# A change to a kernel

A Trainium2 kernel in raw Bass. Each change is traced through the code before it is run; then its result is given, and at the end why.

## The inputs

From the reference program:

~~~python
D_MODEL = 1024
BATCH = 1
SEQ = 512
DEPTH = 2
GRID_W = 64
CTX_LEN = 256
MIX_WIDTH = D_MODEL
NA_HEADS = 6
NA_HEAD_DIM = 64
NA_WIDTH = NA_HEADS * NA_HEAD_DIM
NA_WIN_H = 8
NA_WIN_W = 16
NA_QBLOCK = 16
NA_STRIP = NA_QBLOCK + NA_WIN_W
DIFF_HEADS = 4
DIFF_QK_DIM = 48
DIFF_V_DIM = 2 * DIFF_QK_DIM
DIFF_WIDTH = DIFF_HEADS * DIFF_V_DIM
DIFF_QBLOCK = 128
ROPE_BASE = 10000.0
CONV_WIDTH = MIX_WIDTH - NA_WIDTH - DIFF_WIDTH
CONV_TAPS = 31
COL_SPLITS = (NA_WIDTH, NA_WIDTH, DIFF_WIDTH, DIFF_WIDTH,
              NA_WIDTH, NA_WIDTH, DIFF_WIDTH, DIFF_WIDTH,
              CONV_WIDTH, CONV_WIDTH, CONV_WIDTH)
IN_COLS = 4 * NA_WIDTH + 4 * DIFF_WIDTH + 3 * CONV_WIDTH
EPS = 1e-6
NEG_INF = -1e30
CHUNK = 64
NORM_EPS = 1e-6
FFN_HALF = 0.5
D_FF = 2816
A_HEAD_DIM = 64
A_WIDTH = D_MODEL // 2
A_HEADS = A_WIDTH // A_HEAD_DIM
W_LORA = 64
A_LORA = 64
G_LORA = 128
GN_EPS = 64e-5
A_PROJ = 3 * A_WIDTH + W_LORA + A_LORA + G_LORA
B_WIDTH = D_MODEL // 2
B_BLOCKS = 8
def setup_inputs(seed=0):
    out = dict(first_inputs(seed))
    for name, value in second_inputs(seed + 1).items():
        if name != "x":
            out[name + "_2"] = value
    return out
def setup_inputs(seed=0):
    import zlib
    import numpy as np
    out = dict(_drawn_inputs(seed))
    spreads = {}
    factors = {'na_rpb': 8.0,
     'diff_lq1': 3.847,
     'diff_lk1': 3.18,
     'conv_b': 3.907,
     'conv_ln_b': 6.978,
     'l0_k_k_2': 34.151,
     'l0_k_a_2': 4.872,
     'l0_lnx_b_2': 5.23,
     'l0_gate_a_b_2': 8.0,
     'l0_gate_x_b_2': 8.0,
     'l0_ffn2_post_g_2': 3.397,
     'l1_ffn1_post_g_2': 3.596,
     'l1_ffn2_pre_g_2': 3.256,
     'l1_ffn2_post_g_2': 4.622,
     'l1_mix_post_g_2': 3.031}
    for name, (base, spread) in spreads.items():
        noise = np.random.default_rng([zlib.crc32(name.encode()), seed]).standard_normal(out[name].shape)
        drawn = base * np.exp(spread * noise) if base else spread * noise
        out[name] = __import__('jax').numpy.asarray(drawn.astype(out[name].dtype))
    for name, factor in factors.items():
        out[name] = (out[name] * factor).astype(out[name].dtype)
    return out
~~~

## The kernel

This version passes the check below. Parts that the changes do not touch are left out, as marked.

~~~python
import math
from contextlib import ExitStack
import numpy as np
import concourse.bass as bass
from concourse import mybir
P = 128
D = 1024
DT = D // P
T = 512
TC = 256
TA = T + TC
DEPTH = 2
# ... lines 13 to 16 left out
DF_HEADS, DF_QK = 4, 48
# ... lines 18 to 21 left out
PAD = TAPS // 2
# ... lines 23 to 27 left out
A_W = 512
RW_HEADS = 8
HD = 64
CH = 128
NCH = T // CH
LEVELS = [1, 2, 4, 8, 16, 32, 64]
SB_HEADS = 16
EPS = 1e-6
GN_EPS = 64e-5
# ... lines 37 to 43 left out
def column_table():
# ... lines 45 to 51 left out
        names += [(f + "_pre", 8), (f + "_post", 8)]
    names += [("mu", 14), ("w0", 4), ("a0", 4), ("k_k", 4), ("k_a", 4), ("r_k", 4), ("lnx_g", 4),
              ("lnx_b", 4), ("rconv_w", 16), ("rconv_b", 4), ("ga_b", 4), ("gx_b", 4), ("lam", 4)]
    at, out = 0, {}
    for name, n in names:
        out[name] = (at, n)
        at += n
    return out, at
# ... lines 60 to 66 stand in the diff
def weight_order():
    def groups(l, gs, ctx):
        for g in gs:
            for m in range(4 if g in (2, 6, 7) else 3):
                yield (f"w_in{l}", IN_PIECE[g][m], True)
    for l in range(DEPTH):
        if l == 0:
            for c in range(24):
                yield (f"w_mod{l}", c, False)
        yield from groups(l, NA_GROUPS, l == 0)
        yield from groups(l, LATE_GROUPS, l == 0)
        if l == 0:
            for c in range(24):
                yield ("w_mod1", c, False)
        for c in range(16):
            yield (f"w_out{l}", c, True)
    for name in ("l0_ffn1", "mix0", "l0_ffn2", "l1_ffn1", "mix1", "l1_ffn2"):
        if name == "mix0":
            for c in range(22):
                yield ("l0_w_in", c, True)
            for c in range(8):
                yield ("l0_w_out", c, True)
# ... lines 89 to 105 left out
class Engine:
    def __init__(self, sem):
        self.sem, self.count, self.items, self.reached = sem, 0, [], {}
    def wait(self, after):
        for tok in after:
            if tok is None:
                continue
            sem, value = tok
            if self.reached.get(id(sem), 0) < value:
                self.reached[id(sem)] = value
                self.items.append(lambda e, s=sem, v=value: e.wait_ge(s, v))
    def do(self, fn, after=(), signal=True):
        self.wait(after)
        if signal:
            self.count += 1
            self.items.append(lambda e: fn(e).then_inc(self.sem, 1))
            return (self.sem, self.count)
        self.items.append(fn)
        return None
# ... lines 125 to 127 left out
    def dma(self, out, in_, queue, after=()):
        self.wait(after)
        queue[1] += 16
        s = queue[0]
        self.items.append(lambda e: e.dma_start(out, in_).then_inc(s, 16))
        return (s, queue[1])
# ... lines 134 to 138 left out
        self.buffers, self.n, self.left = buffers, 0, [()] * len(buffers)
    def take(self):
        held = 0
        while self.left[self.n % len(self.buffers)] is None:
            self.n += 1
            held += 1
            assert held < len(self.buffers), "every buffer is held"
        i = self.n % len(self.buffers)
        self.n += 1
        free, self.left[i] = self.left[i], None
        return i, self.buffers[i], list(free)
    def leave(self, i, *tokens):
        self.left[i] = tokens
    def free(self):
        return self.left[self.n % len(self.buffers)] is not None
def build(nc, ins, out_dram, upto=None, probe_dram=None):
# ... lines 155 to 158 left out
    ADD, SUB, MUL, MAX, MIN = ALU.add, ALU.subtract, ALU.mult, ALU.max, ALU.min
    ctx = ExitStack()
    with ctx:
# ... lines 162 to 171 left out
        h_at = nc.sbuf_base
# ... lines 173 to 176 left out
        banks = Ring([pairs[i // 2][:, 512 * (i % 2):512 * (i % 2) + 512] for i in range(8)])
        pe, dve, act, pool, sp = (Engine(sem(n)) for n in ("s_pe", "s_dve", "s_act", "s_pool", "s_sp"))
        raws, splits = Ring(raw_sb), Ring(split_sb)
        raw_q = [[sem(f"s_raw{i}"), 0] for i in range(N_RAW)]
        const_q, par_q, x_q, out_q, gate_q, lora_q, level_q = (
            [sem(n), 0] for n in ("s_const", "s_par", "s_x", "s_out", "s_gate", "s_lora", "s_levels"))
        rpb_q = [[sem(f"s_rpb{i}"), 0] for i in range(2)]
        def C(name, rows=P):
            at, n = CONSTS[name]
            return const[0:rows, at:at + n]
        def col(name, i=0, n=1, rows=P, base=0):
            at = COLUMNS[name][0] + i
            return par[base:base + rows, at:at + n]
        ident, ones, head_ones = C("ident"), C("ones"), C("head_ones")
        class Area:
            made = 0
            def __init__(self, at=None, size=WORK):
                self.at = work_at if at is None else at
                self.end = (h_at + 4 * 2 * DT * TA) if at is not None and at < work_at else work_at + 4 * WORK
            def take(self, *shape, dtype=f32):
                Area.made += 1
                t = nc.alloc_sbuf_tensor_at(f"area{Area.made}", [P, *shape], dtype, offset=self.at)
                self.at += 4 * int(np.prod(shape))
                self.at += -self.at % 32
                assert self.at <= self.end, (self.at - self.end) / 4
                return t[tuple(slice(None) for _ in range(len(shape) + 1))]
# ... lines 203 to 205 left out
        def fence():
            ends = [e.last for e in (pe, dve, act, pool)]
            for e in (dve, act, pool):
                e.wait(ends)
            return ends
# ... lines 211 to 214 left out
        for e in (dve, act, pool, pe):
            e.wait(loaded)
        order = list(weight_order())
        at = {"dma": 0, "split": 0, "use": 0}
# ... lines 219 to 250 left out
        def mm(out, lhsT, rhs, first, last, after=(), signal=None):
            signal = last if signal is None else signal
            return pe.do(lambda e: e.matmul(out, lhsT, rhs, start=first, stop=last, skip_group_check=True),
                         after, signal)
        def mm3(out, w_hi, w_lo, z_hi, z_lo, first, last, after=(), signal=None):
# ... lines 256 to 262 left out
        def tt(e, out, a, b, op, after=()):
            return e.do(lambda g: g.tensor_tensor(out, a, b, op), after)
        def ts(e, out, a, s1, op0, s2=None, op1=None, after=()):
            if op1 is None:
                return e.do(lambda g: g.tensor_scalar(out, a, s1, None, op0), after)
            return e.do(lambda g: g.tensor_scalar(out, a, s1, s2, op0, op1), after)
        def stt(out, a, s, b, op0, op1, after=()):
            return dve.do(lambda g: g.scalar_tensor_tensor(out, a, s, b, op0, op1), after)
        def copy(e, out, a, after=()):
            if e is act:
                return act.do(lambda g: g.activation(out, a, ACT.Copy), after)
            return e.do(lambda g: g.tensor_copy(out, a), after)
        def fn(out, a, f, after=(), scale=1.0, bias=None, accum=None):
            kw = {}
            if bias is not None:
                kw["bias"] = bias
            if accum is not None:
                kw["accum_out"] = accum
            return act.do(lambda g: g.activation(out, a, f, scale=scale, **kw), after)
        def memset(e, out, v, after=()):
            return e.do(lambda g: g.memset(out, v), after)
        def recip(out, a, after=()):
            return dve.do(lambda g: g.reciprocal(out, a), after)
# ... lines 286 to 296 left out
        def mean_square(tiles, n, ring, after, rows=P):
# ... lines 298 to 305 left out
        def rstd_of(out, i, bank, t_mm, n, n_feat, after=(), rows=P, eps=0):
            eps_ap = const[0:rows, CONSTS["eps"][0] + eps:CONSTS["eps"][0] + eps + 1]
            t = fn(out, bank[0:rows, 0:n], ACT.Sqrt, after=[t_mm] + list(after), scale=1.0 / n_feat, bias=eps_ap)
            banks.leave(i, t)
            return recip(out, out, after=[t])
# ... lines 311 to 383 left out
        def split_into(hi, lo, src, after, e_hi=None, e_lo=None):
            t_hi = copy(e_hi or act, hi, src, after=after)
            return [t_hi, tt(e_lo or pool, lo, src, hi.bitcast(f32), SUB, after=[t_hi] + list(after))]
        def project_out(names_of, k_tiles, total, y, sq, after, add=False, last=True):
# ... lines 388 to 425 left out
        def transpose(out, in_, after=(), signal=False):
            k = in_.shape[0]
            return pe.do(lambda e: e.transpose(out, in_, ident[0:k, 0:k]), after, signal)
        def modulation(l, area, filler=None):
# ... lines 430 to 551 left out
        def late_stage(l, total, area, mix, h, h_ready, mod_area):
# ... lines 553 to 627 left out
            def fill(n):
                for _ in range(n):
                    next(taps, None)
# ... lines 631 to 682 left out
            for (c0, c1) in spans(total):
# ... lines 684 to 686 left out
                for m in range(2):
                    tm = mm(bank[:, 0:w], ones, y[:, m, at_:at_ + w], m == 0, m == 1, after=[dve.last] + free)
# ... lines 689 to 695 left out
                for m in range(2):
                    yy = y[:, m, at_:at_ + w]
                    t1 = stt(yy, yy, col(f"ln_g{l}", m), rs[:, 0:w], MUL, MUL, after=[t])
                    t1 = fn(yy, yy, ACT.Silu, after=[t1], bias=col(f"ln_b{l}", m))
                    tt(dve, mix[:, 7 + m, c0:c1], yy, mix[:, 7 + m, c0:c1], MUL, after=[t1])
        def first_layer(l, total, x_toks):
# ... lines 702 to 717 left out
            ends = fence()
            h_area = Area(h_at)
# ... lines 720 to 727 left out
            sq = Ring([area.take(T) for _ in range(2)])
# ... lines 729 to 737 left out
        def ffn(name, f, x_toks):
            ends = fence()
# ... lines 740 to 745 left out
            hi, lo = h
            ends = fence()
# ... lines 748 to 750 left out
            sq = Ring([area.take(T) for _ in range(2)])
            for half in range(2):
                gate = {}
                def consume(m, c0, c1, b, t):
# ... lines 755 to 759 left out
                    r, sg_t, t1 = gate.pop(j)
                    k, a_t, free = act_r.take()
# ... lines 762 to 764 left out
                    t_lo = tt(dve, a_lo[:, j, :], a_t, a_hi[:, j, :].bitcast(f32), SUB, after=[t_hi] + a_free)
# ... lines 766 to 769 left out
                sums = project_out(lambda m: [(name + f"_w_out{half}", 2 * m, FFN_K[0]),
                                              (name + f"_w_out{half}", 2 * m + 1, FFN_K[1])],
                                   [(a_hi[:, k, :], a_lo[:, k, :]) for k in range(n_half)], T, y, sq, [dve.last],
                                   add=(half == 1), last=(half == 1))
            return add_normed(T, lambda j, s: half_g[:, f, j:j + 1], y, sums, Area(mark))
        def even_mixer(x_toks):
            ends = fence()
            h, h_ready = norm(T, lambda j, s: col("l0_mix_pre", j), None, x_toks, ends, Area())
            fence()
            area = Area()
            pa = area.take(14, T + 1)
            mixed = area.take(8, T)
            z = memset(pool, pa[:, :, 0:1], 0.0)
            at_rw = area.at
            tmp = Ring([area.take(T) for _ in range(2)])
            def into_pa(base):
                def go(m, c0, c1, b, t):
                    i = base + m
                    t = copy(act, pa[:, i, 1:T + 1], b, after=[t])
                    r, d, free = tmp.take()
                    t1 = tt(pool, d, pa[:, i, 0:T], pa[:, i, 1:T + 1], SUB, after=[t, z] + free)
                    t2 = stt(pa[:, i, 1:T + 1], d, col("mu", i), pa[:, i, 1:T + 1], MUL, ADD, after=[t1])
                    tmp.leave(r, t2)
                    return t
                return go
            names = [("l0_w_in", c) for c in range(22)]
            project(names[:14], P, h, h_ready, T, into_pa(0))
# ... lines 797 to 806 stand in the diff
            t = fn(c8[:, 0:4], c8[:, 0:4], ACT.Exp, after=[t], scale=-1.0)
            t = fn(c8[:, 0:4], c8[:, 0:4], ACT.Ln, after=[t], bias=ones[:, 0:1])
# ... lines 809 to 921 stand in the diff
            k_area = pa[:, 4:8, 1:T + 1]
# ... lines 923 to 967 stand in the diff
                        b0 = 64 * g
                        t = mm(bank[:, n * P:(n + 1) * P], ar[b0:b0 + 64, 0, n, cs], b_t[b0:b0 + 64, n, cs],
                               True, True, after=free)
                    xs, xts = x_m[:, 4 * g:4 * g + 4, :], xt_m[:, 4 * g:4 * g + 4, :]
# ... lines 972 to 1065 stand in the diff
                banks.leave(i, t)
            ends = fence()
            return out_of_mixer("l0_w_out", mixed, ends, "l0_mix_post", Area(at_rw))
        def out_of_mixer(w_name, z, ends, gain, area):
            h_area = Area(h_at)
            z_hi, z_lo = h_area.take(8, T, dtype=f32r), h_area.take(8, T, dtype=f32r)
            y = h_area.take(DT, T)
            t_in = []
            for k in range(8):
                t_in += split_into(z_hi[:, k, :], z_lo[:, k, :], z[:, k, :], ends, e_lo=dve if k % 2 else pool)
            sq = Ring([area.take(T) for _ in range(2)])
            sums = project_out(lambda m: [(w_name, m, 8)], [(z_hi[:, k, :], z_lo[:, k, :]) for k in range(8)],
                               T, y, sq, t_in)
            return add_normed(T, lambda j, s: col(gain, j), y, sums, area)
        def stick_breaking(x_toks):
            ends = fence()
            h, h_ready = norm(T, lambda j, s: col("l1_mix_pre", j), None, x_toks, ends, Area())
            fence()
            area = Area()
# ... lines 1085 to 1087 left out
            project(names[:16], P, h, h_ready, T, lambda m, c0, c1, b, t:
                    ts(dve, qk[:, m, :], b, HD ** -0.5 if m < 8 else 1.0, MUL, after=[t]))
            project(names[16:], P, h, h_ready, T, to_tokens(v, P, T, vt))
            ready = [act.last, dve.last, pe.last]
            for e in (act, dve, pool):
                e.wait(ready)
# ... lines 1094 to 1101 left out
            def block(tiles, j):
                i, at_ = at_j[j]
# ... lines 1104 to 1108 left out
            def scores(h):
                b0, tile = 64 * (h % 2), h // 2
# ... lines 1111 to 1153 left out
            def values(h):
                i_a, at_t, t_at = heads.pop(h)
                b0 = 64 * (h % 2)
# ... lines 1157 to 1170 left out
            ends = fence()
# ... lines 1172 to 1184 left out
        sp.wait([done])
# ... lines 1186 to 1201 left out
def constants():
    f = np.float32
    out = np.zeros((P, N_CONST), f)
    def put(name, v):
        at, n = CONSTS[name]
        out[:v.shape[0], at:at + n] = v
# ... lines 1208 to 1212 left out
    half = 24
    for b in range(0, 96, half):
# ... lines 1215 to 1217 left out
    put("rot", rot)
    put("half", (np.arange(96) >= DF_QK).astype(f)[:, None])
    put("eps", np.tile(np.array([[EPS, GN_EPS]], f), (P, 1)))
    t = np.arange(T)
    inv = (f(10000.0) ** (-np.arange(0, 24, 2, dtype=f) / f(24))).astype(f)
    cs, sn = np.zeros((96, T), f), np.zeros((96, T), f)
    for q in range(2):
        for part, pos in ((0, t // GRID_W), (1, t % GRID_W)):
            ang = (pos.astype(f)[None, :] * inv[:, None]).astype(f)
            for hh in range(2):
                o = q * 48 + part * 24 + hh * 12
                cs[o:o + 12], sn[o:o + 12] = np.cos(ang), np.sin(ang)
    put("cos", cs)
    put("sin", sn)
    qc = GRID_W - 1 - np.arange(P) % GRID_W
    st = np.clip(qc - WIN_W // 2, 0, GRID_W - WIN_W)
    kc = np.arange(GRID_W)
    ok = (kc[None, :] >= st[:, None]) & (kc[None, :] < st[:, None] + WIN_W)
# ... lines 1236 to 1242 stand in the diff
    return out
def level_mask(n):
    i, j = np.arange(P)[:, None] // n, np.arange(P)[None, :] // n
    m = ((i % 2 == 1) & (j == i - 1)).astype(np.float32)
    return m, m.T
def lay_out(inp):
    f = np.float32
    I = {k: np.asarray(v) for k, v in inp.items()}
# ... lines 1251 to 1254 left out
    def put(name, v, rows=P):
        at, n = COLUMNS[name]
        par[:v.shape[0], at:at + n] = v
    def cols(v):
        return v.reshape(-1, P).T
    for l in range(DEPTH):
        put(f"b_mod{l}", cols(I["b_mod"][l]))
        put(f"g_pre{l}", cols(I["g_pre"][l]))
        put(f"g_post{l}", cols(I["g_post"][l]))
        put(f"subln{l}", I["diff_subln_g"][l][:, None])
        put(f"conv_w{l}", I["conv_w"][l].reshape(TAPS, 2, P).transpose(2, 1, 0).reshape(P, 2 * TAPS))
# ... lines 1266 to 1273 left out
        for g, at in IN_PIECE.items():
# ... lines 1275 to 1296 left out
        for half in range(2):
# ... lines 1298 to 1322 left out
    at = 0
# ... lines 1324 to 1328 left out
def kernel(**inputs):
# ... lines 1330 to 1333 left out
    ins = {n: nc.dram_tensor(f"in_{n}", a.shape, mybir.dt.float32, kind="ExternalInput").ap()
# ... lines 1335 to 1341 left out
~~~

## The check

Each version is built for the chip and then run in the instruction-level simulator with its race detector on. The run must end, and the outputs must be finite and agree with the reference within bounds. A version can fail by a data race, a semaphore race, a deadlock, NaN or inf, wrong values, a read of memory that it has not written, or a refusal by the build. The simulator fills memory that was never written with NaN and refuses most reads of bytes that still belong to an earlier tile.

## Change 1, to the kernel above

~~~diff
--- before.py
+++ after.py
@@ -60,7 +60,7 @@
 COLUMNS, N_COLUMNS = column_table()
 CONSTS, N_CONST = {}, 0
 for _name, _n in (("ident", 128), ("ones", 128), ("head_ones", 128), ("rot", 96), ("half", 1), ("eps", 2),
-                  ("cos", 512), ("sin", 512), ("na_mask", 64), ("upper", 256), ("lower", 128),
+                  ("cos", 512), ("sin", 512), ("na_mask", 64), ("upper", 256), ("pick", 128),
                   ("suffix", 128), ("minus", 128), ("turn", 128)):
     CONSTS[_name] = (N_CONST, _n)
     N_CONST += _n
@@ -797,10 +797,23 @@
             project(names[14:], P, h, h_ready, T,
                     lambda m, c0, c1, b, t: copy(act if m % 2 else dve, mixed[:, m, :], b, after=[t]))
             t_pa = [act.last, dve.last, pool.last]
+            ends = fence()
+            h_area = Area(h_at)
+            ar = h_area.take(2, 4, T)
+            b_t, k_t = h_area.take(4, T), h_area.take(4, T)
+            v_c = h_area.take(A_W)
+            lora = h_area.take(2, T)
+            state, state_mid = h_area.take(4, HD), h_area.take(4, HD)
+            gw = h_area.take(2, 4 * HD)
+            xc, a_t, u_t = (h_area.take(T) for _ in range(3))
+            w2, a2, g2 = lora[0:64, 0, :], lora[64:128, 0, :], lora[:, 1, :]
             area = Area(at_rw)
-            xc, a_t, u_t, tm = area.take(T), area.take(T), area.take(T), area.take(T)
-            gw = area.take(2, 4 * HD)
-            t_gw = sp.dma(gw.rearrange("p a b -> p (a b)"), ins["gate_w"], gate_q, after=t_pa)
+            glo = area.take(T)
+            tot = area.take(4, 3 * NCH)
+            levels = area.take(14, P)
+            tok_l = sp.dma(lora.rearrange("p a b -> p (a b)"), ins["lora"], lora_q, after=ends)
+            t_gw = sp.dma(gw.rearrange("p a b -> p (a b)"), ins["gate_w"], gate_q, after=ends)
+            tok_v = sp.dma(levels.rearrange("p a b -> p (a b)"), ins["levels"], level_q, after=ends)
             lam = col("lam", 0, 4)
             c8 = small[:, C8:C8 + 16]
             t = fn(c8[:, 0:4], lam, ACT.Abs)
@@ -809,113 +822,131 @@
             t1 = ts(dve, c8[:, 4:8], lam, -1.0, MUL, 0.0, MAX)
             t1 = tt(dve, c8[:, 8:12], c8[:, 0:4], c8[:, 4:8], ADD, after=[t, t1])
             t_c8 = ts(dve, c8[:, 12:16], c8[:, 8:12], -8.0, MUL, after=[t1])
+            def rglru(free):
+                tm = pa[:, 13, 1:T + 1]
+                t_end = list(free)
+                for p in range(4):
+                    xb, gb = mixed[:, p, :], mixed[:, 4 + p, :]
+                    t = ts(dve, xc, xb, col("rconv_w", 4 * p + 3), MUL, col("rconv_b", p), ADD, after=t_end)
+                    yield
+                    for k in range(3):
+                        s = 3 - k
+                        t = stt(xc[:, s:T], xb[:, 0:T - s], col("rconv_w", 4 * p + k), xc[:, s:T], MUL, ADD,
+                                after=[t])
+                        yield
+                    outs = []
+                    for g, bias in ((0, "ga_b"), (1, "gx_b")):
+                        i, bank, bfree = banks.take()
+                        for b0 in (0, 64):
+                            tg = mm(bank[b0:b0 + 64, :], gw[b0:b0 + 64, g, p * HD:(p + 1) * HD], xc[b0:b0 + 64],
+                                    True, True, after=[t, t_gw] + bfree)
+                        tg = fn(a_t if g == 0 else u_t, bank[:, :], ACT.Sigmoid, after=[tg] + t_end, bias=col(bias, p))
+                        banks.leave(i, tg)
+                        outs.append(tg)
+                    yield
+                    t1 = ts(dve, a_t, a_t, c8[:, 12 + p:13 + p], MUL, after=outs + [t_c8])
+                    t5 = tt(dve, u_t, u_t, xc, MUL, after=[outs[1]])
+                    t2 = fn(tm, a_t, ACT.Tanh, after=[t1] + t_end, scale=-1.0)
+                    t3 = fn(a_t, a_t, ACT.Exp, after=[t2])
+                    yield
+                    t4 = tt(dve, xb, a_t, a_t, MUL, after=[t3])
+                    yield
+                    t4 = stt(tm, xb, 1.0, tm, ADD, MUL, after=[t4, t2])
+                    t4 = fn(tm, tm, ACT.Sqrt, after=[t4])
+                    yield
+                    t5 = tt(dve, u_t, u_t, tm, MUL, after=[t4, t5])
+                    yield
+                    t5 = dve.do(lambda g_, o=xb, a=a_t, b=u_t: g_.tensor_tensor_scan(o, a, b, 0.0, MUL, ADD),
+                                [t5, t3])
+                    t6 = fn(tm, gb, ACT.Square, after=[t5])
+                    yield
+                    t6 = ts(dve, tm, tm, 0.044715, MUL, 1.0, ADD, after=[t6])
+                    yield
+                    t6 = tt(dve, tm, tm, gb, MUL, after=[t6])
+                    t6 = fn(tm, tm, ACT.Tanh, after=[t6], scale=math.sqrt(2.0 / math.pi))
+                    yield
+                    t6 = stt(tm, tm, 1.0, gb, ADD, MUL, after=[t6])
+                    yield
+                    t6 = stt(gb, tm, 0.5, xb, MUL, MUL, after=[t6])
+                    t_end = [t6]
+                    yield
+            chunk_at = area.at
+            lo, root = area.take(T), area.take(T)
+            wt, at_ = area.take(4, T), area.take(4, T)
+            start = area.take(NCH, CH + 1)
+            decays = [(area.take(NCH, CH + 1), area.take(NCH, CH + 1)) for _ in range(2)]
+            pick = C("pick")
+            t_start = memset(pool, start, 0.0)
+            t_start = memset(pool, start[:, :, 0:1], 1.0, after=[t_start])
+            t_zero = [memset(pool, d[:, :, 0:1], 0.0) for two in decays for d in two]
+            t_lo = [fn(lo[0:64], pa[0:64, 12, 1:T + 1], ACT.Tanh), copy(act, lo[64:128], pa[64:128, 12, 1:T + 1])]
+            t_glo = fn(glo, pa[:, 13, 1:T + 1], ACT.Sigmoid)
+            t_w, t_a, t_kk, t_sq = [], [], [], []
             for p in range(4):
-                xb = mixed[:, p, :]
-                t = ts(dve, xc, xb, col("rconv_w", 4 * p + 3), MUL, col("rconv_b", p), ADD,
-                       after=t_pa + [act.last, dve.last, pe.last])
-                for k in range(3):
-                    s = 3 - k
-                    t = stt(xc[:, s:T], xb[:, 0:T - s], col("rconv_w", 4 * p + k), xc[:, s:T], MUL, ADD, after=[t])
-                outs = []
-                for g, bias in ((0, "ga_b"), (1, "gx_b")):
-                    i, bank, free = banks.take()
-                    for b0 in (0, 64):
-                        tg = mm(bank[b0:b0 + 64, :], gw[b0:b0 + 64, g, p * HD:(p + 1) * HD], xc[b0:b0 + 64], True, True,
-                                after=[t, t_gw] + free)
-                    dst = a_t if g == 0 else u_t
-                    tg = fn(dst, bank[:, :], ACT.Sigmoid, after=[tg, dve.last], bias=col(bias, p))
-                    banks.leave(i, tg)
-                    outs.append(tg)
-                t1 = ts(dve, a_t, a_t, c8[:, 12 + p:13 + p], MUL, after=outs + [t_c8])
-                t2 = fn(tm, a_t, ACT.Tanh, after=[t1], scale=-1.0)
-                t3 = fn(a_t, a_t, ACT.Exp, after=[t2])
-                t4 = tt(dve, xb, a_t, a_t, MUL, after=[t3])
-                t4 = stt(tm, xb, 1.0, tm, ADD, MUL, after=[t4, t2])
-                t4 = fn(tm, tm, ACT.Sqrt, after=[t4])
-                t5 = tt(dve, u_t, u_t, xc, MUL, after=[outs[1]])
-                t5 = tt(dve, u_t, u_t, tm, MUL, after=[t4, t5])
-                t5 = dve.do(lambda g_, o=xb, a=a_t, b=u_t: g_.tensor_tensor_scan(o, a, b, 0.0, MUL, ADD),
-                            [t5, t3])
-                gb = mixed[:, 4 + p, :]
-                t6 = fn(tm, gb, ACT.Square, after=[t5])
-                t6 = ts(dve, tm, tm, 0.044715, MUL, 1.0, ADD, after=[t6])
-                t6 = tt(dve, tm, tm, gb, MUL, after=[t6])
-                t6 = fn(tm, tm, ACT.Tanh, after=[t6], scale=math.sqrt(2.0 / math.pi))
-                t6 = stt(tm, tm, 1.0, gb, ADD, MUL, after=[t6])
-                t6 = stt(gb, tm, 0.5, xb, MUL, MUL, after=[t6])
-            ends = fence()
-            h_area = Area(h_at)
-            ar = h_area.take(2, 4, T)
-            b_t, k_t = h_area.take(4, T), h_area.take(4, T)
-            v_all = h_area.take(NCH, A_W)
-            lora = h_area.take(2, T)
-            tok_l = sp.dma(lora.rearrange("p a b -> p (a b)"), ins["lora"], lora_q, after=ends)
-            w2, a2, g2 = lora[0:64, 0, :], lora[64:128, 0, :], lora[:, 1, :]
-            def v_tok(c, h):
-                return v_all[:, c, h * HD:(h + 1) * HD]
-            area = Area(at_rw)
-            glo = area.take(T)
-            tot = area.take(4, 2 * NCH)
-            levels = area.take(14, P)
-            tok_v = sp.dma(levels.rearrange("p a b -> p (a b)"), ins["levels"], level_q, after=ends)
-            chunk_at = area.at
-            lo = area.take(T)
-            sc = [area.take(T) for _ in range(4)]
-            pb = area.take(NCH, CH + 1)
-            ones_row = area.take(CH)
-            t = fn(lo[0:64], pa[0:64, 12, 1:T + 1], ACT.Tanh)
-            t = copy(act, lo[64:128], pa[64:128, 12, 1:T + 1])
-            t = fn(glo, pa[:, 13, 1:T + 1], ACT.Sigmoid)
-            t_one = memset(pool, ones_row, 1.0)
-            t_pb = memset(pool, pb[:, :, 0:1], 1.0)
-            ready = [t, t_one, t_pb]
+                i, bank, free = banks.take()
+                t = mm(bank[:, :], w2[:, p * P:(p + 1) * P], lo[0:64], True, True, after=free + [tok_l] + t_lo)
+                t_w.append(fn(wt[:, p, :], bank[:, :], ACT.Sigmoid, after=[t], bias=col("w0", p)))
+                banks.leave(i, t_w[p])
+                i, bank, free = banks.take()
+                t = mm(bank[:, :], a2[:, p * P:(p + 1) * P], lo[64:128], True, True, after=free)
+                t_a.append(fn(at_[:, p, :], bank[:, :], ACT.Sigmoid, after=[t], bias=col("a0", p)))
+                banks.leave(i, t_a[p])
+                t_kk.append(ts(dve, b_t[:, p, :], pa[:, 4 + p, 1:T + 1], col("k_k", p), MUL))
+                t_sq.append(fn(k_t[:, p, :], b_t[:, p, :], ACT.Square, after=[t_kk[p]]))
+            def per_head(src, after):
+                i, bank, free = banks.take()
+                for p in range(4):
+                    t = mm(bank[32 * p:32 * p + 32, :], head_ones[:, 48:80], src(p), True, True,
+                           after=free + [after[p]], signal=True)
+                return i, bank, t
+            def to_heads(v, p, after):
+                i, bank, free = banks.take()
+                return i, bank, mm(bank[:, :], pick[32 * p:32 * p + 32, :], v[32 * p:32 * p + 32], True, True,
+                                   after=free + after)
+            i, bank, t = per_head(lambda p: k_t[:, p, :], t_sq)
+            t = fn(root, bank[:, :], ACT.Sqrt, after=[t])
+            banks.leave(i, t)
+            t = ts(dve, root, root, 1e-12, MAX, after=[t])
+            t = recip(root, root, after=[t])
+            for p in range(4):
+                i, bank, t2 = to_heads(root, p, [t])
+                t_kk[p] = tt(dve, b_t[:, p, :], b_t[:, p, :], bank[:, :], MUL, after=[t2])
+                banks.leave(i, t_kk[p])
             def by_chunk(v):
                 return v.rearrange("p (c n) -> p c n", c=NCH)
-            t_first = None
+            def each_token(v):
+                return v.rearrange("p (c n) -> p c n", n=1).broadcast_to((P, NCH, CH + 1))
+            d_free = [[], []]
             for p in range(4):
                 r, k, v = (pa[:, 4 * q + p, 1:T + 1] for q in range(3))
-                wt, at_, kk, km = sc
-                i, bank, free = banks.take()
-                tm_ = mm(bank[:, :], w2[:, p * P:(p + 1) * P], lo[0:64], True, True, after=free + [tok_l] + ready)
-                t1 = fn(wt, bank[:, :], ACT.Sigmoid, after=[tm_, dve.last, pool.last], bias=col("w0", p))
-                banks.leave(i, t1)
-                i, bank, free = banks.take()
-                tm_ = mm(bank[:, :], a2[:, p * P:(p + 1) * P], lo[64:128], True, True, after=free)
-                t2 = fn(at_, bank[:, :], ACT.Sigmoid, after=[tm_], bias=col("a0", p))
-                banks.leave(i, t2)
-                t1 = fn(wt, wt, ACT.Exp, after=[t1], scale=-math.exp(-0.5))
-                t3 = ts(dve, kk, k, col("k_k", p), MUL, after=[t1, pe.last])
-                t4 = fn(km, kk, ACT.Square, after=[t3])
-                i, bank, free = banks.take()
-                t4 = mm(bank[:, :], head_ones, km, True, True, after=free + [t4])
-                t4 = fn(km, bank[:, :], ACT.Sqrt, after=[t4])
-                banks.leave(i, t4)
-                t4 = ts(dve, km, km, 1e-12, MAX, after=[t4])
-                t4 = recip(km, km, after=[t4])
-                t4 = tt(dve, kk, kk, km, MUL, after=[t4])
-                for c in range(NCH):
-                    t5 = dve.do(lambda g, c=c: g.tensor_tensor_scan(pb[:, c, 1:CH + 1], wt[:, c * CH:(c + 1) * CH],
-                                                                    ones_row, 1.0, MUL, MUL),
-                                [t1, t_one, t_pb] + ([t_first] if t_first else []))
-                t5 = copy(dve, tot[:, p, 0:NCH], pb[:, :, CH // 2], after=[t5])
-                t5 = recip(tot[:, p, NCH:2 * NCH], tot[:, p, 0:NCH], after=[t5])
-                for c in range(NCH):
-                    t6 = ts(dve, pb[:, c, :], pb[:, c, :], tot[:, p, NCH + c:NCH + c + 1], MUL, after=[t5])
-                t7 = copy(dve, tot[:, p, NCH:2 * NCH], pb[:, :, CH], after=[t6])
-                t8 = stt(by_chunk(ar[:, 0, p, :]), by_chunk(kk), -1.0, pb[:, :, 0:CH], MUL, MUL, after=[t4, t7])
-                t9 = tt(dve, by_chunk(ar[:, 1, p, :]), by_chunk(r), pb[:, :, 1:CH + 1], MUL, after=[t7])
-                t10 = recip(pb[:, :, 1:CH + 1], pb[:, :, 1:CH + 1], after=[t9, t8])
-                t11 = tt(dve, kk, kk, at_, MUL, after=[t8, t2])
-                t12 = tt(dve, by_chunk(b_t[:, p, :]), by_chunk(kk), pb[:, :, 1:CH + 1], MUL, after=[t10, t11])
-                t13 = ts(dve, at_, at_, -1.0, ADD, col("k_a", p), MUL, after=[t11])
-                t13 = stt(k, at_, 1.0, k, ADD, MUL, after=[t13, t3])
-                t14 = tt(dve, by_chunk(k_t[:, p, :]), by_chunk(k), pb[:, :, 1:CH + 1], MUL, after=[t10, t13])
-                t_first = memset(dve, pb[:, :, 0:1], 1.0, after=[t14])
+                dec, inv = decays[p % 2]
+                kk, a_p = b_t[:, p, :], at_[:, p, :]
+                td = []
+                for d, sign in ((dec, -1.0), (inv, 1.0)):
+                    t = fn(d[:, :, 1:CH + 1], by_chunk(wt[:, p, :]), ACT.Exp,
+                           after=[t_w[p]] + t_zero + d_free[p % 2], scale=sign * math.exp(-0.5))
+                    td.append(dve.do(lambda g, d=d: g.tensor_tensor_scan(
+                        d.rearrange("p c n -> p (c n)"), d.rearrange("p c n -> p (c n)"),
+                        start.rearrange("p c n -> p (c n)"), 0.0, MUL, ADD), [t, t_start]))
+                mid, end, inv_mid = (tot[:, p, n * NCH:(n + 1) * NCH] for n in range(3))
+                t1 = copy(dve, mid, dec[:, :, CH // 2], after=td)
+                t2 = copy(dve, inv_mid, inv[:, :, CH // 2], after=td)
+                t3 = tt(dve, dec, dec, each_token(inv_mid), MUL, after=[t1, t2])
+                t4 = tt(dve, inv, inv, each_token(mid), MUL, after=[t1, t2])
+                t5 = copy(dve, end, dec[:, :, CH], after=[t3])
+                t9 = tt(pool, by_chunk(ar[:, 1, p, :]), by_chunk(r), dec[:, :, 1:CH + 1], MUL, after=[t3])
+                t8 = stt(by_chunk(ar[:, 0, p, :]), by_chunk(kk), -1.0, dec[:, :, 0:CH], MUL, MUL, after=[t_kk[p], t3])
+                t11 = tt(pool, kk, kk, a_p, MUL, after=[t8, t_a[p]])
+                t12 = tt(pool, by_chunk(kk), by_chunk(kk), inv[:, :, 1:CH + 1], MUL, after=[t4, t11])
+                t13 = ts(dve, a_p, a_p, -1.0, ADD, col("k_a", p), MUL, after=[t11])
+                t13 = stt(k, a_p, 1.0, k, ADD, MUL, after=[t13])
+                t14 = tt(dve, by_chunk(k_t[:, p, :]), by_chunk(k), inv[:, :, 1:CH + 1], MUL, after=[t4, t13])
                 t15 = stt(r, r, col("r_k", p), k, MUL, MUL, after=[t13, t9])
                 i, bank, free = banks.take()
                 t15 = mm(bank[:, :], head_ones, r, True, True, after=free + [t15])
                 t15 = tt(dve, r, bank[:, :], v, MUL, after=[t15])
                 banks.leave(i, t15)
+                d_free[p % 2] = [t5, t9, t12, t14, t8]
             ends = fence()
             area = Area(chunk_at)
             x_m, xt_m, m_ab_t, m_ak_t, m_rb_t, m_rk_t, t1_m = (area.take(8, P) for _ in range(7))
@@ -923,45 +954,57 @@
             b_tok, k_tok = k_area[:, 0, :], k_area[:, 1, :]
             sa, rhs = k_area[:, 2, :], k_area[:, 3, :]
             m_off = Ring([area.take(4, P) for _ in range(2)])
-            state, state_mid = h_area.take(4, HD), h_area.take(4, HD)
             upper = C("upper").rearrange("p (a b) -> p a b", a=2)
-            lower = C("lower")
             for e in (dve, pool):
                 e.wait([tok_v])
             lv = lambda n, tr: levels[:, 2 * n + tr, :]
             t_s = memset(dve, state, 0.0)
+            beside = rglru(ends)
+            def fill(n=1):
+                for _ in range(n):
+                    next(beside, None)
+            def v_tok(h):
+                return v_c[:, h * HD:(h + 1) * HD]
             def slot_of(h):
                 return 4 * (h % 2) + h // 2
             def rep(m, n):
                 return m.rearrange("p (a b) -> p a b", a=1).broadcast_to((P, n, P))
+            def halves(v, n, odd):
+                return v.rearrange("p g (a t n) -> p g a t n", t=2, n=n)[:, :, :, odd, :]
+            def packed(bank, n):
+                return bank[:, 0:256].rearrange("p (g a n) -> p g a n", g=4, n=n)
             for c in range(NCH):
                 cs = slice(c * CH, (c + 1) * CH)
-                gate_c = [act.last, dve.last, pool.last, pe.last]
                 for e in (act, dve, pool):
-                    e.wait(gate_c)
-                for src, dst in ((lambda p: pa[:, 8 + p, 1 + c * CH:1 + (c + 1) * CH], None),
+                    e.wait([pe.last])
+                for src, dst in ((lambda p: pa[:, 8 + p, 1 + c * CH:1 + (c + 1) * CH], v_c),
                                  (lambda p: b_t[:, p, cs], b_tok), (lambda p: k_t[:, p, cs], k_tok)):
                     i, bank, free = banks.take()
                     for p in range(4):
                         t = transpose(bank[:, p * P:(p + 1) * P], src(p), after=free + ends, signal=(p == 3))
-                    t2 = copy(act, v_all[:, c, :] if dst is None else dst, bank[:, :], after=[t])
+                    t2 = copy(act, dst, bank[:, :], after=[t])
                     banks.leave(i, t2)
+                t_tok = t2
+                t_m = {}
+                def masked(left, m1, m2, half):
+                    for odd in range(2):
+                        i, bank, free = banks.take()
+                        b0 = 64 * odd
+                        for n in range(2):
+                            pair = 2 * half + n
+                            t = mm(bank[:, n * 256:(n + 1) * 256].rearrange("p (a b) -> p a b", a=2),
+                                   left[b0:b0 + 64, pair, cs], ar[b0:b0 + 64, :, pair, cs], True, True,
+                                   after=free + ends)
+                        v4 = bank[:, :].rearrange("p (n a b) -> p n a b", n=2, a=2)
+                        at4 = 4 * odd + 2 * half
+                        for a_, m in ((0, m1), (1, m2)):
+                            t2 = tt(dve, m[:, at4:at4 + 2, :], v4[:, :, a_, :], rep(upper[:, a_, :], 2), MUL,
+                                    after=[t])
+                        banks.leave(i, t2)
+                        t_m[odd] = t2
                 for half in range(2):
-                    for left, m1, m2 in ((b_t, m_ab_t, m_rb_t), (k_t, m_ak_t, m_rk_t)):
-                        for odd in range(2):
-                            i, bank, free = banks.take()
-                            b0 = 64 * odd
-                            for n in range(2):
-                                pair = 2 * half + n
-                                t = mm(bank[:, n * 256:(n + 1) * 256].rearrange("p (a b) -> p a b", a=2),
-                                       left[b0:b0 + 64, pair, cs], ar[b0:b0 + 64, :, pair, cs], True, True,
-                                       after=free + ends)
-                            v4 = bank[:, :].rearrange("p (n a b) -> p n a b", n=2, a=2)
-                            at4 = 4 * odd + 2 * half
-                            for a_, m in ((0, m1), (1, m2)):
-                                t2 = tt(dve, m[:, at4:at4 + 2, :], v4[:, :, a_, :], rep(upper[:, a_, :], 2), MUL,
-                                        after=[t])
-                            banks.leave(i, t2)
+                    masked(b_t, m_ab_t, m_rb_t, half)
+                t_xs = [None, None]
                 for g in range(2):
                     i, bank, free = banks.take()
                     for n in range(4):
@@ -972,94 +1015,109 @@
                     t = tt(dve, xs, bank[:, :].rearrange("p (n b) -> p n b", n=4), rep(lv(0, 0), 4), MUL, after=[t])
                     banks.leave(i, t)
                     t = tt(dve, xs, xs, rep(ident, 4), ADD, after=[t])
-                    t = tt(dve, xts, m_ab_t[:, 4 * g:4 * g + 4, :], rep(lv(0, 1), 4), MUL, after=[dve.last])
-                    t_x = tt(dve, xts, xts, rep(ident, 4), ADD, after=[t])
-                t_xs = [t_x, t_x]
+                    t = tt(dve, xts, m_ab_t[:, 4 * g:4 * g + 4, :], rep(lv(0, 1), 4), MUL, after=[t_m[g]])
+                    t_xs[g] = tt(dve, xts, xts, rep(ident, 4), ADD, after=[t])
+                for half in range(2):
+                    masked(k_t, m_ak_t, m_rk_t, half)
                 for n_l in range(1, 7):
+                    size = 2 ** n_l
+                    t_c = [None, None]
                     for g in range(2):
                         gs4 = slice(4 * g, 4 * g + 4)
                         r_, off, ofree = m_off.take()
-                        t_off = tt(pool, off, m_ab_t[:, gs4, :], rep(lv(n_l, 1), 4), MUL, after=[t_x] + ofree)
+                        t_off = tt(pool, off, m_ab_t[:, gs4, :], rep(lv(n_l, 1), 4), MUL, after=[t_m[g]] + ofree)
                         i, bank, free = banks.take()
                         for n in range(4):
                             t = mm(bank[:, n * P:(n + 1) * P], off[:, n, :], x_m[:, 4 * g + n, :], True, True,
                                    after=free + [t_off, t_xs[g]])
                         m_off.leave(r_, pe.last)
-                        tc1 = copy(act, t1_m[:, gs4, :], bank[:, :].rearrange("p (n b) -> p n b", n=4),
-                                   after=[t])
-                        banks.leave(i, tc1)
-                        outs = []
-                        i2, bank2, free2 = banks.take()
-                        for n in range(4):
-                            t = mm(bank2[:, n * P:(n + 1) * P], t1_m[:, 4 * g + n, :], xt_m[:, 4 * g + n, :], True, True,
-                                   after=free2 + [tc1])
+                        t_c[g] = copy(act, t1_m[:, gs4, :], bank[:, :].rearrange("p (n b) -> p n b", n=4), after=[t])
+                        banks.leave(i, t_c[g])
+                    for g in range(2):
+                        gs4 = slice(4 * g, 4 * g + 4)
+                        one = lambda n: slice(4 * g + n, 4 * g + n + 1)
                         if n_l < 6:
                             i3, bank3, free3 = banks.take()
                             for n in range(4):
-                                t3_ = mm(bank3[:, n * P:(n + 1) * P], xt_m[:, 4 * g + n, :], t1_m[:, 4 * g + n, :],
-                                         True, True, after=free3)
-                            t4_ = tt(dve, x_m[:, gs4, :], x_m[:, gs4, :],
-                                     bank3[:, :].rearrange("p (n b) -> p n b", n=4), ADD, after=[t3_, dve.last])
-                            banks.leave(i3, t4_)
-                        t_xs[g] = tt(dve, xt_m[:, gs4, :], xt_m[:, gs4, :],
-                                     bank2[:, :].rearrange("p (n b) -> p n b", n=4), ADD, after=[pe.last])
+                                t3 = mm(packed(bank3, size)[:, n], xt_m[:, 4 * g + n, :],
+                                        halves(t1_m[:, one(n), :], size, 0)[:, 0], True, True, after=free3 + [t_c[g]])
+                            xe = halves(x_m[:, gs4, :], size, 0)
+                            t3 = tt(dve, xe, xe, packed(bank3, size), ADD, after=[t3, t_xs[g]])
+                            banks.leave(i3, t3)
+                        i2, bank2, free2 = banks.take()
+                        for n in range(4):
+                            t = mm(packed(bank2, size)[:, n], t1_m[:, 4 * g + n, :],
+                                   halves(xt_m[:, one(n), :], size, 1)[:, 0], True, True, after=free2 + [t_c[g]])
+                        xo = halves(xt_m[:, gs4, :], size, 1)
+                        t_xs[g] = tt(dve, xo, xo, packed(bank2, size), ADD, after=[t, t_xs[g]])
                         banks.leave(i2, t_xs[g])
+                        fill()
                 for p in range(4):
                     t_sm = ts(dve, state_mid[:, p, :], state[:, p, :], tot[:, p, c:c + 1], MUL, after=[t_s])
+                t_r = []
                 for odd in range(2):
                     i, bank, free = banks.take()
                     b0 = 64 * odd
                     for n in range(4):
                         o = bank[:, n * HD:(n + 1) * HD]
                         mm(o, ar[b0:b0 + 64, 0, n, cs], state_mid[b0:b0 + 64, n, :], True, False,
-                           after=free + [t_sm, act.last])
-                        t = mm(o, m_ak_t[:, 4 * odd + n, :], v_tok(c, 2 * n + odd), False, True)
+                           after=free + [t_sm, t_tok, t_m[1]])
+                        t = mm(o, m_ak_t[:, 4 * odd + n, :], v_tok(2 * n + odd), False, True)
                     t = copy(act, rhs[:, 256 * odd:256 * odd + 256], bank[:, 0:256], after=[t])
+                    t_r.append(t)
                     banks.leave(i, t)
+                fill()
                 i, bank, free = banks.take()
                 for h in range(8):
                     t2 = mm(bank[:, h * HD:(h + 1) * HD], xt_m[:, h, :], rhs[:, h * HD:(h + 1) * HD], True, True,
-                            after=free + [t] + t_xs)
+                            after=free + t_r + t_xs)
                 t_sa = copy(act, sa, bank[:, :], after=[t2])
                 banks.leave(i, t_sa)
-                i, bank, free = banks.take()
-                for h in range(8):
-                    b0 = 64 * (h % 2)
-                    o = bank[b0:b0 + 64, (h // 2) * P:(h // 2 + 1) * P]
-                    mm(o, state_mid[b0:b0 + 64, h // 2, :], ar[b0:b0 + 64, 1, h // 2, cs], True, False,
-                       after=free + [t_sa])
-                    m_h = slot_of(h)
-                    mm(o, sa[:, m_h * HD:(m_h + 1) * HD], m_rb_t[:, m_h, :], False, False)
-                    t_y = mm(o, v_tok(c, h), m_rk_t[:, m_h, :], False, True)
                 i2, bank2, free2 = banks.take()
                 for h in range(8):
                     b0 = 64 * (h % 2)
                     o = bank2[b0:b0 + 64, (h // 2) * HD:(h // 2 + 1) * HD]
                     m_h = slot_of(h)
-                    mm(o, b_tok[:, h * HD:(h + 1) * HD], sa[:, m_h * HD:(m_h + 1) * HD], True, False, after=free2)
-                    t_n = mm(o, k_tok[:, h * HD:(h + 1) * HD], v_tok(c, h), False, True)
+                    mm(o, k_tok[:, h * HD:(h + 1) * HD], v_tok(h), True, False, after=free2)
+                    t_n = mm(o, b_tok[:, h * HD:(h + 1) * HD], sa[:, m_h * HD:(m_h + 1) * HD], False, True, after=[t_sa])
                 t_s = tt(dve, state, state_mid, bank2[:, 0:256].rearrange("p (a b) -> p a b", a=4), ADD, after=[t_n])
                 banks.leave(i2, t_s)
                 for p in range(4):
                     t_s2 = ts(dve, state[:, p, :], state[:, p, :], tot[:, p, NCH + c:NCH + c + 1], MUL, after=[t_s])
                 t_s = t_s2
-                y_c, sq_c = x_m[:, 0:4, :], x_m[:, 4:8, :]
-                t = copy(act, y_c, bank[:, :].rearrange("p (a b) -> p a b", a=4), after=[t_y, dve.last])
+                i, bank, free = banks.take()
+                for h in range(8):
+                    b0 = 64 * (h % 2)
+                    o = bank[b0:b0 + 64, (h // 2) * P:(h // 2 + 1) * P]
+                    mm(o, state_mid[b0:b0 + 64, h // 2, :], ar[b0:b0 + 64, 1, h // 2, cs], True, False, after=free)
+                    m_h = slot_of(h)
+                    mm(o, sa[:, m_h * HD:(m_h + 1) * HD], m_rb_t[:, m_h, :], False, False)
+                    t_y = mm(o, v_tok(h), m_rk_t[:, m_h, :], False, True)
+                t = copy(act, pa[:, 8:12, 1 + c * CH:1 + (c + 1) * CH], bank[:, :].rearrange("p (a b) -> p a b", a=4),
+                         after=[t_y])
                 banks.leave(i, t)
+            fill(100)
+            y_at = lambda p: pa[:, 8 + p, 1:T + 1]
+            ends = fence()
+            sq = [x_m[:, 0:4, :], x_m[:, 4:8, :], xt_m[:, 0:4, :], xt_m[:, 4:8, :]]
+            sq = [v.rearrange("p a b -> p (a b)") for v in sq]
+            root = t1_m[:, 0:4, :].rearrange("p a b -> p (a b)")
+            t_sq = []
+            for p in range(4):
                 i, bank, free = banks.take()
-                flat = lambda v: v.rearrange("p a b -> p (a b)")
-                t = mm(bank[:, :], head_ones, flat(y_c), True, True, after=free + [t])
-                t = stt(flat(y_c), bank[:, :], -1.0 / HD, flat(y_c), MUL, ADD, after=[t])
+                t = mm(bank[:, :], head_ones, y_at(p), True, True, after=free + ends)
+                t = stt(y_at(p), bank[:, :], -1.0 / HD, y_at(p), MUL, ADD, after=[t])
                 banks.leave(i, t)
-                t2 = fn(flat(sq_c), flat(y_c), ACT.Square, after=[t])
-                i, bank, free = banks.take()
-                t2 = mm(bank[:, :], head_ones, flat(sq_c), True, True, after=free + [t2])
-                t2 = rstd_of(flat(sq_c), i, bank, t2, 512, HD, eps=1)
-                tt(dve, mixed[:, 0:4, cs], y_c, sq_c, MUL, after=[t2])
+                t_sq.append(fn(sq[p], y_at(p), ACT.Square, after=[t]))
+            i, bank, t = per_head(lambda p: sq[p], t_sq)
+            t_rs = rstd_of(root, i, bank, t, T, HD, eps=1)
             for p in range(4):
                 m = mixed[:, p, :]
-                t = ts(dve, m, m, col("lnx_g", p), MUL, col("lnx_b", p), ADD, after=[dve.last])
-                t = tt(dve, m, m, pa[:, p, 1:T + 1], ADD, after=[t])
+                i, bank, t = to_heads(root, p, [t_rs])
+                t = tt(dve, m, bank[:, :], y_at(p), MUL, after=[t])
+                banks.leave(i, t)
+                t = ts(dve, m, m, col("lnx_g", p), MUL, col("lnx_b", p), ADD, after=[t])
+                t = tt(pool, m, m, pa[:, p, 1:T + 1], ADD, after=[t])
                 i, bank, free = banks.take()
                 t2 = mm(bank[:, :], g2[:, p * P:(p + 1) * P], glo, True, True, after=free)
                 t = tt(dve, m, bank[:, :], m, MUL, after=[t, t2])
@@ -1236,7 +1294,7 @@
     put("na_mask", np.where(ok, f(0), f(NEG)).astype(f))
     i, j = np.arange(P)[:, None], np.arange(P)[None, :]
     put("upper", np.concatenate([(i < j), (i <= j)], 1).astype(f))
-    put("lower", (j < i).astype(f))
+    put("pick", (i % 32 == 16 * (j // HD)).astype(f))
     put("suffix", -(i >= j).astype(f))
     put("turn", np.kron(np.eye(2), np.eye(GRID_W)[::-1]).astype(f))
     put("minus", -np.ones((P, P), f))
~~~

### Trace

1. The hunks, in order.
 - Constants: `lower` becomes `pick`, still 128 columns.
 - Mixer setup: `ar`, `b_t`, `k_t`, `v_c`, `lora`, `state`, `gw`, `xc`, `a_t` and `u_t` move to the h area. Three DMAs wait for `ends`.
 - The recurrent block becomes the generator `rglru`, with `tm` on `pa[:, 13]`.
 - Decay preparation uses two buffer pairs, `decays`, with scans over all chunks flattened. `per_head` and `to_heads` replace full-width norms.
 - Chunk loop: `v_c` per chunk, `masked`, half-width inverse updates, `fill`, and y written into `pa[:, 8:12]`.
 - Tail: the group norm runs after the loop. `constants()` fills `pick`.

2. Is `pick` right? Row i is one where `i % 32 == 16 * (j // HD)`: row 0 of each quadrant for j < 64, row 16 for j ≥ 64. `head_ones[:, 48:80]` gives 16 columns of head 0 and 16 of head 1, so row 0 holds the first head's sum and row 16 the second's. The operands start at partition 0, 32, 64 or 96, which the Trainium skill's page "TensorE: Matmul & The Clock Gate" allows. This agrees.

3. Does the h area fit? `self.end` is h_at + 4·2·8·768 = 49152 bytes. In floats: ar 4096, b_t 2048, k_t 2048, v_c 512, lora 1024, state and state_mid 512, gw 512, three T buffers 1536. The sum is 12288 floats = 49152 bytes, and each piece is a multiple of 32 bytes. The assertion is `<=`, so it fits exactly. In the work area the chunk phase grows only by `tot`, from 32 to 48 floats, 64 bytes. The first phase takes 7700 floats after `chunk_at`, below the second's 7168 + 1024. The value of `WORK` is left out.

4. Can the DMAs meet old readers? All three carry `after=ends`, and `t_gw`, `tok_l` and `tok_v` are waited on by their users. `b_t` is first written by dve, which waited in `fence`. No open access.

5. Does `rglru` collide between trips? For p = 0 it starts from `ends`. For p = 1 the writer of `xc` waits for `t_end = [t6]`, which descends through the scan and `outs` from the matmuls reading `xc`. `a_t` and `u_t` have the same ancestry. Both banks are taken and left between two yields, so no bank is held over a yield. There are 14 yields per p, 56 in all. The loop gives 13·4 = 52 calls and `fill(100)` drains the rest. `glo` read `pa[:, 13]` before the later fence, so `tm` may overwrite it.

6. Does the half-width inverse hold? At size 2, `halves` of one slot gives [P, 32, 2], 64 columns; `packed` gives 64 per slot, 256 in four. At size 64 it gives one block of 64. `off` has only odd-row, even-column blocks, so x changes in even halves and its transpose in odd halves. The dve write of `xe` waits for `t3`, which follows the earlier PE read of `x_m`, since matmuls complete in program order. The write of `xo` waits for bank2's last matmul. The next `t1_m` copy waits for a later matmul still. These close.

7. Is `v_c` safe across chunks? At each chunk start `e.wait([pe.last])` holds act, dve and pool, and the matmul reading `v_c` waits for `t_tok`. y overwrites `pa[:, 8:12]` at columns whose transpose finished before `t_tok`. This closes.

8. The scans: who makes column 0 of each chunk zero? The writers are `t_zero = [memset(pool, d[:, :, 0:1], 0.0) ...]`, once, before the p loop, the scan, and after it `t3` and `t4`. `start` has 1 in column 0 and 0 elsewhere. The scan computes state = d·state + start over 4·129 = 516 elements. A reset at each chunk needs d = 0 in columns 0, 129, 258 and 387.
 - p = 0 uses `decays[0]`. All four columns are 0, so each chunk starts at 1. The scan output is d itself, so column 0 now holds 1.
 - Then `t3 = tt(dve, dec, dec, each_token(inv_mid), MUL)` makes dec's column 0 `inv_mid`, and `t4` makes inv's column 0 `mid`.
 - p = 1 uses `decays[1]`, with the same result.

9. p = 2 returns to `decays[0]`. The exponential writes only `d[:, :, 1:CH + 1]`. `d_free` orders the reuse but writes nothing. Does another line write column 0? None of the printed lines between does, and the removed `t_first = memset(dve, pb[:, :, 0:1], 1.0, ...)` has no successor. Chunk 0 is still right, since initial state 0 gives 1. At element 129 the scan computes mid₁·(end of chunk 0) + 1 for inv, and inv_mid₁·end + 1 for dec. Neither is 1. The error multiplies the whole chunk and compounds through chunks 2 and 3.

10. How large is it? Take even the mildest case, decay near 1: the chunk starts become 1, 2, 3, 4 in both scans. `ar` carries dec·inv_mid, so S², and `b_t` carries inv·mid, another S². The products in `m_ab_t` for chunk 3 are then 256 times too large. With a per-chunk log decay L, inv starts chunks 1 to 3 near exp(L/2), exp(L) and exp(3L/2), and the combined scale grows further. The inverse of a 128-row triangular matrix is built from products of those entries over up to 127 steps. For entries in the tens or more, such products can readily pass fp32's exponent range. Infinity followed by inf − inf or 0·inf yields NaN, which travels by `sa` and `state` into `mixed`. With L near 39, the raw inv of chunk 3 itself reaches about exp(97), beyond fp32.

11. Is there an earlier stop? The other decay accesses are ordered: pool's `t9` and `t12` are in `d_free`, as are `t8` and `t14`. `r` is overwritten only after `t9`, and `a_p` only after `t11`. The stale column is written memory of the same tile, so it is no uninitialised read.

12. Weighing: the missing zero in column 0 for p = 2 and 3 occurs on every schedule and corrupts chunks 1 to 3 of heads 4 to 7. The values are certainly wrong. Whether they stay finite rests on the decay inputs, but the scale error feeds a 128-step inverse and should overflow. The forecast is non-finite values, with finite wrong values as the alternative.

Verdict before the run: it produces NaN or inf (chance of passing: 4 in 100).

### Result

The version produced NaN or inf.

~~~text
NonfiniteError: area142_190 has 21 nonfinite elements, 0.031795058139534885%
~~~

## Trying a fix

Steps 8 to 10 found this. 21 elements at 0.031795% make 66048, that is 128 · 516, the size of one [P, NCH, CH + 1] decay buffer; overflow in its last stretch fits step 10. Column 0 must return to zero before every pair of scans.

~~~diff
--- before.py
+++ after.py
@@ -879,5 +879,4 @@
             t_start = memset(pool, start, 0.0)
             t_start = memset(pool, start[:, :, 0:1], 1.0, after=[t_start])
-            t_zero = [memset(pool, d[:, :, 0:1], 0.0) for two in decays for d in two]
             t_lo = [fn(lo[0:64], pa[0:64, 12, 1:T + 1], ACT.Tanh), copy(act, lo[64:128], pa[64:128, 12, 1:T + 1])]
             t_glo = fn(glo, pa[:, 13, 1:T + 1], ACT.Sigmoid)
@@ -924,6 +923,7 @@
                 td = []
                 for d, sign in ((dec, -1.0), (inv, 1.0)):
+                    t_zero = memset(dve, d[:, :, 0:1], 0.0, after=d_free[p % 2])
                     t = fn(d[:, :, 1:CH + 1], by_chunk(wt[:, p, :]), ACT.Exp,
-                           after=[t_w[p]] + t_zero + d_free[p % 2], scale=sign * math.exp(-0.5))
+                           after=[t_w[p], t_zero] + d_free[p % 2], scale=sign * math.exp(-0.5))
                     td.append(dve.do(lambda g, d=d: g.tensor_tensor_scan(
                         d.rearrange("p c n -> p (c n)"), d.rearrange("p c n -> p (c n)"),
~~~

Each scan now meets zeros in columns 0, 129, 258 and 387, so every chunk starts at 1. With 128 tokens the raw inverse stays below exp(78), inside fp32. The memset waits for `d_free`, whose `t8` and `t14` follow the multiplications that wrote column 0, and the scan waits through the exponential. No space is added, and no wait points forward. The remaining risk is a race or numerical slip in the chunk loop or tail that the non-finite stop hid. Chance of passing: 84 in 100.

The patched version passed the check.

The pass confirms the missing clear and shows no second fault that the check finds; the patched version was not run on a chip. The patch cures the fault but orders too much. The exponential skips column 0, yet it now waits for `t_zero` in dve's queue: behind dve's work for the previous `p`, and for `inv` behind the scan of `dec`. Only the scan needs that token; a clear on pool could supply it.

## Why change 1 failed

The deciding rule is the scan's recurrence, d · state + start, read from the code: it restarts only where d is zero. Before the change each chunk had its own scan with initial value 1.0, and `t_first` reset `pb[:, :, 0:1]` for the next `p`. A chip runs the same fp32 arithmetic and would be harmed; not run.

The trace in hindsight. Steps 8 and 9 decided it. Step 9's "Neither is 1" is too strong for `dec`: there the added term is about exp(-L/2), which can round away beside 1 at large L. For `inv` it holds.

Step 6 names the blocks of `off` as the matmul applies them. The stored tile is a part of the upper-triangular `m_ab_t`, so its blocks are even-row, odd-column; the conclusion about the halves stands.

Step 1 lists too much as moved: `ar`, `b_t`, `k_t`, `lora` and `state` were taken from `h_area` before the change too, and `v_c` replaces `v_all` there. Only `gw`, `xc`, `a_t` and `u_t` come over from the work area.

Step 3 is slightly off: "takes 7700 floats". Five pieces of 516 floats are padded by 4 each, so 7720, still below 8192.

Step 12's expected route, "feeds a 128-step inverse and should overflow", is not what was reported: nonfinite values stood already in a buffer of the decays' size. Step 10's closing remark, the raw `inv` near exp(97), is the likely route, though the L near 39 in it was a guess. By the growth given there, the end of chunk 3 is near exp(2.5L), which passes fp32 once L exceeds about 35.5.

Step 3 also rested on the left-out `WORK`, and step 2 on the left-out layout of `head_ones`. The other counts hold, among them 12288 floats, 14 yields per `p` and 52 calls of `fill`.

To carry over. When per-chunk scans are merged into one scan that restarts through a sentinel element, check that the sentinel holds its restart value at every scan. Where the scan or later products are written in place over it, as here, it must be rewritten before the buffer is scanned again.
